# A change to a kernel

A Trainium2 kernel in Tile for eight cores. Each change is traced through the code before it is run; then its result is given, and at the end why.

## The inputs

From the reference program:

~~~python
D_MODEL = 2048
BATCH = 1
SEQ = 512
DEPTH = 1
A_HEADS = 8
A_HEAD_DIM = 64
A_WIDTH = A_HEADS * 2 * A_HEAD_DIM
B_HEADS = 8
B_HEAD_DIM = 128
B_WIDTH = B_HEADS * B_HEAD_DIM
B_GROUPS = ((128, 1), (512, 4), (2048, 16))
C_WIDTH = 1024
C_CONV = 3
N_BRANCH = 3
Q_BLOCK = 128
N_ALIBI = A_HEADS + len(B_GROUPS) * B_HEADS
RMS_EPS = 1e-6
SPLIT_SIZES = ([A_WIDTH] * 4
               + [B_WIDTH] * (3 * len(B_GROUPS))
               + [B_WIDTH]
               + [C_WIDTH] * 4
               + [N_BRANCH * D_MODEL])
N_IN = int(sum(SPLIT_SIZES))
SPLIT_POINTS = [int(v) for v in np.cumsum(SPLIT_SIZES)[:-1]]
kernel_name = "hybrid_diffattn_dilated_shortconv_gated_merge"
_drawn_inputs = setup_float32
def setup_float32(seed: int = 0) -> dict:
    key = jax.random.key(0)
    ks = jax.random.split(key, 16)
    f32 = jnp.float32
    nrm = lambda k, shape, s: (jax.random.normal(k, shape, f32) * s).astype(f32)
    return {
        "x": nrm(ks[0], (BATCH, SEQ, D_MODEL), 1.0),
        "norm_g": 1.0 + nrm(ks[1], (DEPTH, D_MODEL), 0.02),
        "w_in": nrm(ks[2], (DEPTH, D_MODEL, N_IN), D_MODEL ** -0.5),
        "gate_b": nrm(ks[3], (DEPTH, N_BRANCH * D_MODEL), 0.02),
        "lambda_q1": nrm(ks[4], (DEPTH, A_HEAD_DIM), 0.1),
        "lambda_k1": nrm(ks[5], (DEPTH, A_HEAD_DIM), 0.1),
        "lambda_q2": nrm(ks[6], (DEPTH, A_HEAD_DIM), 0.1),
        "lambda_k2": nrm(ks[7], (DEPTH, A_HEAD_DIM), 0.1),
        "subln_g": 1.0 + nrm(ks[8], (DEPTH, 2 * A_HEAD_DIM), 0.02),
        "conv_w": nrm(ks[9], (DEPTH, C_CONV, C_WIDTH), C_CONV ** -0.5),
        "w_branch_a": nrm(ks[10], (DEPTH, A_WIDTH, D_MODEL), A_WIDTH ** -0.5),
        "w_branch_b": nrm(ks[11], (DEPTH, B_WIDTH, D_MODEL), B_WIDTH ** -0.5),
        "w_branch_c": nrm(ks[12], (DEPTH, C_WIDTH, D_MODEL), C_WIDTH ** -0.5),
        "w_out": nrm(ks[13], (DEPTH, D_MODEL, D_MODEL), D_MODEL ** -0.5),
        "final_g": 1.0 + nrm(ks[14], (D_MODEL,), 0.02),
    }
def setup_float32(seed=0):
    import zlib
    import numpy as np
    out = dict(_drawn_inputs(seed))
    spreads = {}
    factors = {'norm_g': 3.526,
     'gate_b': 8.0,
     'lambda_q1': 2.884,
     'lambda_k1': 7.938,
     'lambda_q2': 8.0,
     'lambda_k2': 3.275,
     'subln_g': 8.0,
     'final_g': 2.784}
    for name, (base, spread) in spreads.items():
        noise = np.random.default_rng([zlib.crc32(name.encode()), seed]).standard_normal(out[name].shape)
        drawn = base * np.exp(spread * noise) if base else spread * noise
        out[name] = __import__('jax').numpy.asarray(drawn.astype(out[name].dtype))
    for name, factor in factors.items():
        out[name] = (out[name] * factor).astype(out[name].dtype)
    return out
def setup_inputs():
    return {k: jnp.asarray(v).astype(jnp.bfloat16) for k, v in setup_float32(0).items()}
~~~

## The kernel

This version passes the check below. Lines that stand in the diff are not repeated here, as marked.

~~~python
import math
import numpy as np
import concourse.bass as bass
import concourse.tile as tile
from concourse import mybir
BF = mybir.dt.bfloat16
F32 = mybir.dt.float32
ALU = mybir.AluOpType
AF = mybir.ActivationFunctionType
AX = mybir.AxisListType
S = 512
D = 2048
KT = 16
EPS = 1e-6
BIG = 1.0e32
GROUPS = [list(range(8))]
# ... lines 17 to 22 stand in the diff
        "w_branch_c": (None, None, c8),
        "w_out": (None, None, c8),
        "final_g": (c8,),
    }
def _tables():
    p = np.arange(128)[:, None]
    u = np.arange(512)[None, :]
    da = (p + 384 - u).astype(np.float32)
    da = np.where(da >= 0, da, BIG).astype(np.float32)
    u = np.arange(515)[None, :]
    d1 = (4 * p + 3 - u).astype(np.float32)
    d1 = np.where((d1 >= 0) & (d1 <= 128), d1, BIG).astype(np.float32)
    j = np.arange(128)[None, :]
    d2 = np.where(p >= j, 4.0 * (p - j), BIG).astype(np.float32)
    d3 = np.where((p >= j) & ((p - j) % 4 == 0), 4.0 * (p - j), BIG).astype(np.float32)
    dist = np.concatenate([da, d1, d2, d3], axis=1)
    sl = (2.0 ** (-8.0 * np.arange(1, 33) / 32)).astype(np.float32)
    slopes = np.zeros((8, 128, 4), np.float32)
    for c in range(8):
        for i, n in enumerate((c, 8 + c, 16 + c, 24 + c)):
            slopes[c, :, i] = -sl[n]
    return dist, slopes
def kernel(tc: tile.TileContext, ins: dict, outs: list) -> None:
    nc = tc.nc
    out = outs[0]
    x = ins["x"]
    w_in = ins["w_in"]
    dist_np, slopes_np = _tables()
    dist_d = nc.inline_tensor(dist_np, name="alibi_dist")
    slope_d = nc.inline_tensor(slopes_np, name="alibi_slope")
# ... lines 53 to 63 stand in the diff
        tc.tile_pool(name="big", bufs=1) as bp,
        tc.tile_pool(name="ov", bufs=1) as ov,
        tc.tile_pool(name="tmp", bufs=2) as tp,
        tc.tile_pool(name="acc", bufs=6, space=bass.MemoryType.PSUM) as pacc,
        tc.tile_pool(name="ptp", bufs=2, space=bass.MemoryType.PSUM) as ptp,
        tc.manual_schedule(engines={mybir.EngineType.PE, mybir.EngineType.SP}),
    ):
        wz = cp.tile([128, 512], BF, name="wz")
        nc.vector.memset(wz[:], 1.0)
        warm = ptp.tile([128, 512], F32, tag="tp", name="warm")
        for _ in range(7):
            nc.tensor.matmul(warm[:], wz[:, 0:128], wz[:], start=True, stop=True)
        identf = cp.tile([128, 128], F32, name="identf")
        nc.gpsimd.memset(identf[:], 1.0)
        nc.gpsimd.affine_select(
# ... lines 79 to 106 stand in the diff
            return wt
        def gload(b):
            pair = []
            for h in range(2):
                wt = wp.tile([128, 8, 256], BF, tag="w", name="wgt")
                nc.sync.dma_start(out=wt[:], in_=wsrc(G0 + 2048 * b, 8 * h, 8 * h + 8, n=256))
                pair.append(wt)
# ... lines 114 to 121 stand in the diff
        for i, n in enumerate(("lambda_q1", "lambda_k1", "lambda_q2", "lambda_k2")):
            nc.sync.dma_start(out=lam4[:, i, :], in_=ins[n][0:1, :].to_broadcast([128, 64]))
        gfin = cp.tile([128, 256], BF, name="gfin")
        nc.sync.dma_start(out=gfin[:], in_=ins["final_g"][:].unsqueeze(0).to_broadcast([128, 256]))
        dist = cp.tile([128, 512 + 515 + 256], F32, name="dist")
        nc.sync.dma_start(out=dist[:], in_=dist_d[:, :])
        nc.sync.dma_start(out=wvm[:, :, 0, :], in_=wsrc(B0 + 1024 * 5, 0, KT))
        nc.sync.dma_start(out=wvm[:, :, 1, :], in_=wsrc(B0 + 1024 * 8, 0, KT))
# ... lines 130 to 139 stand in the diff
            wt = wp.tile([128, 8, 256], BF, tag="w", name="wbr")
            nc.sync.dma_start(out=wt[:], in_=ins[n][0].rearrange("(ko p) c -> p ko c", p=128))
            wbr[b] = wt
        wo = []
        for h in range(2):
            wt = wp.tile([128, 8, 256], BF, tag="w", name="wot")
            nc.sync.dma_start(
# ... lines 147 to 152 stand in the diff
            nc.gpsimd.dma_start(
# ... lines 154 to 186 stand in the diff
            nc.vector.tensor_tensor(rsplit[:, 1, :], rstd[:], rsplit[:, 0, :], ALU.subtract)
            for h in range(2):
                nc.vector.tensor_tensor(
                    diag[:, h, :, :], ident[:].unsqueeze(1).to_broadcast([128, 4, 128]),
                    rsplit[:, h, :].unsqueeze(2).to_broadcast([128, 4, 128]), ALU.mult,
                )
        rbc = cp.tile([128, S], F32, name="rbc")
        rstd4 = cp.tile([128, 4], F32, name="rstd4")
        def bcast_rstd():
            prs = ptp.tile([128, 512], F32, tag="tp", name="prs")
            for h in range(2):
                nc.tensor.matmul(
                    prs[:], wz[:, 0:128], diag[:, h, :, :].rearrange("p t s -> p (t s)"), start=h == 0, stop=h == 1
                )
            nc.scalar.copy(rbc[:], prs[:])
        def col_rstd():
            rsel = tp.tile([128, 4, 128], F32, tag="t2", bufs=6, name="rsel")
            nc.vector.tensor_tensor(
                rsel[:], rbc[:].rearrange("p (i t) -> p t i", t=4),
# ... lines 206 to 241 stand in the diff
                ljunk = tp.tile([128, 64], F32, tag="ljunk", name="ljunk")
                nc.vector.tensor_tensor_reduce(
                    ljunk[:], lam4[:, 2 * i, :], lam4[:, 2 * i + 1, :], 1.0, 0.0, ALU.mult, ALU.add, lw[:, i:i + 1]
                )
            le = cp.tile([128, 2], F32, name="le")
            nc.scalar.activation(le[:], lw[:], AF.Exp)
            lam_init = 0.8 - 0.6 * math.exp(-0.3 * 0)
            nc.vector.tensor_sub(nlam[:], le[:, 1:2], le[:, 0:1])
            nc.vector.tensor_scalar(nlam[:], nlam[:], -lam_init, None, ALU.add)
            for i, (a, b) in enumerate(((0, 512), (512, 1027), (1027, 1155), (1155, 1283))):
                nc.gpsimd.tensor_scalar(dist[:, a:b], dist[:, a:b], slope[:, i:i + 1], None, ALU.mult)
        bias = dist
        vn = bp.tile([128, 4, 256], BF, name="vn")
        vm = bp.tile([128, 4, 256], BF, name="vm")
        def vproj(dst, T, rows, w, r):
# ... lines 257 to 263 stand in the diff
        qs, ks = [], []
        sb = 128 ** -0.5
        perm = lambda ap: ap.rearrange("p (i t) -> p t i", t=4)
        thg = bp.tile([128, 2, 3, S], BF, name="thg")
        def gate_out(acc, b, dt):
            z = tp.tile([128, S], F32, tag="t2", bufs=6, name="zg")
            nc.vector.tensor_tensor(z[:], acc[:], rbc[:], ALU.mult)
            nc.scalar.activation(
                thg[:, dt, b, :], z[:], AF.Tanh, scale=0.5, bias=gb_half[:, 2 * b + dt:2 * b + dt + 1]
            )
        def q_out(acc, g):
            q = bp.tile([128, 4, 128], BF, name=f"qb{g}")
            nc.vector.scalar_tensor_tensor(q[:], perm(acc[:]), sb, perm(rbc[:]), ALU.mult, ALU.mult)
            qs.append(q)
        def k_out(acc, g):
            k = bp.tile([128, 4, 128], BF, name=f"kb{g}")
            if g == 0:
                nc.vector.tensor_tensor(k[:].rearrange("p a b -> p (a b)"), acc[:], rbc[:], ALU.mult)
            else:
                nc.vector.tensor_tensor(k[:], perm(acc[:]), perm(rbc[:]), ALU.mult)
            ks.append(k)
# ... lines 285 to 291 stand in the diff
        q_out(acc1[2], 1)
        k_out(acc1[3], 1)
        col_rstd()
        gate_consts()
        gate_out(acc1[4], 0, 0)
        gate_out(acc1[5], 0, 1)
        for dt in range(2):
# ... lines 299 to 305 stand in the diff
        q_out(plain_proj(w_bq2), 2)
        k_out(plain_proj(w_bk2), 2)
        for T in range(4):
            vproj(vn, T, slice(128 * T, 128 * T + 128), wvn, rstd)
        late_consts()
        for t in range(4):
            vproj(vm, t, slice(t, S, 4), wvm, rstd4)
        steps = {}
        slot = [0]
        def at(k, fn):
            steps.setdefault(k, []).append(fn)
        def tick():
            for fn in steps.pop(slot[0], []):
                fn()
            slot[0] += 1
        def proj(wt, c0=0):
            acc = pacc.tile([128, S], F32, tag="acc", name="pj")
            for ko in range(KT):
# ... lines 324 to 330 stand in the diff
            z = tp.tile([128, S], F32, tag="t2", bufs=6, name="z_" + name)
            nc.vector.tensor_tensor(z[:], acc[:], rbc[:], ALU.mult)
            th = tp.tile([128, S], F32, tag="t2", bufs=6, name="th_" + name)
            nc.scalar.activation(th[:], z[:], AF.Tanh, scale=0.5)
            r = bp.tile([128, S], BF, name="silu_" + name)
            at(slot[0], lambda: nc.vector.scalar_tensor_tensor(r[:], th[:], 1.0, z[:], ALU.add, ALU.mult))
            return r
        yb = bp.tile([128, S], BF, name="yb")
        ya = bp.tile([128, S], BF, name="ya")
        yc = bp.tile([128, S], BF, name="yc")
        st_b = {}
        sil = {}
        def b_scores(t):
            p1 = pacc.tile([128, 512], F32, tag="acc", name="s1")
            nc.tensor.matmul(p1[:], qs[0][:, t, :], ks[0][:].rearrange("p a b -> p (a b)"), start=True, stop=True)
            p2 = pacc.tile([128, 256], F32, tag="acc", name="s2")
            nc.tensor.matmul(p2[:, 0:128], qs[1][:, t, :], ks[1][:, t, :], start=True, stop=True)
            nc.tensor.matmul(p2[:, 128:256], qs[2][:, t, :], ks[2][:, t, :], start=True, stop=True)
            sc = tp.tile([128, 768], F32, tag="sc", name="sc")
            mx = tp.tile([128, 8], F32, tag="mx", bufs=4, name="mx")
            nc.vector.tensor_tensor_reduce(
                sc[:, 0:512], p1[:], bias[:, 512 + 3 - t:1024 + 3 - t], 1.0, -3.0e38, ALU.add, ALU.max, mx[:, 0:1]
            )
            nc.vector.tensor_tensor_reduce(
                sc[:, 512:768], p2[:], bias[:, 1027:1283], 1.0, mx[:, 0:1], ALU.add, ALU.max, mx[:, 1:2]
            )
            nc.vector.tensor_scalar(mx[:, 2:3], mx[:, 1:2], -1.0, None, ALU.mult)
            pb = tp.tile([128, 768], BF, tag="pb", bufs=4, name="pb")
            nc.scalar.activation(pb[:], sc[:], AF.Exp, bias=mx[:, 2:3], accum_out=mx[:, 3:4])
            st_b[t] = pb, mx
        def b_norm(t):
            pb, mx = st_b[t]
            nc.vector.reciprocal(mx[:, 4:5], mx[:, 3:4])
            nc.vector.tensor_scalar(pb[:], pb[:], mx[:, 4:5], None, ALU.mult)
            st_b[t] = pb
        spans = [(0, 128), (0, 128)] + [(32 * j, min(32 * j + 64, 128)) for j in range(4)]
        offs = [sum(q1 - q0 for q0, q1 in spans[:n]) for n in range(7)]
        def b_trans(t):
            pT = ptp.tile([128, offs[6]], F32, tag="tp", name="pT")
            for n, (q0, q1) in enumerate(spans):
                j = (n + 4) % 6
                nc.tensor.matmul(
                    pT[:, offs[n]:offs[n + 1]], st_b[t][:, 128 * j:128 * j + 128], ident[:, q0:q1], start=True, stop=True
                )
            pts = tp.tile([128, 512], BF, tag="pts", name="pts")
            nc.scalar.copy(pts[:, 0:offs[6]], pT[:])
            st_b[t] = pts
        def b_pv(t):
            pts = st_b[t]
            po = pacc.tile([128, 128], F32, tag="acc", name="po")
            for n, (q0, q1) in enumerate(spans):
                lhs = vn[:, n - 2, 128:256] if n >= 2 else vm[:, t, 128 * n:128 * n + 128]
                nc.tensor.matmul(po[:, q0:q1], lhs, pts[:, offs[n]:offs[n + 1]], start=n == 0, stop=n == 5)
            ob = tp.tile([128, 128], F32, tag="ob4", bufs=4, name="ob4")
            nc.scalar.copy(ob[:], po[:])
            st_b[t] = ob
        def b_out():
            for t in range(4):
                nc.vector.scalar_tensor_tensor(
                    yb[:, t:S:4], st_b[t][:], 0.5, sil["bz"][:, t:S:4], ALU.mult, ALU.mult
                )
        st_a = {}
        qk = {}
        def a_scores(T):
            n = 128 * (T + 1)
            pbs = []
            for m in range(2):
                ps = pacc.tile([128, 512], F32, tag="acc", name="sa")
                nc.tensor.matmul(
                    ps[:, 0:n], qk["q"][64 * m:64 * m + 64, 128 * T:128 * T + 128], qk["k"][64 * m:64 * m + 64, 0:n],
                    start=True, stop=True,
                )
                sc = tp.tile([128, 768], F32, tag="sc", name="sca")
                mx = tp.tile([128, 8], F32, tag="mx", bufs=4, name="mxa")
                nc.vector.tensor_tensor_reduce(
                    sc[:, 0:n], ps[:, 0:n], bias[:, 384 - 128 * T:512], 1.0, -3.0e38, ALU.add, ALU.max, mx[:, 0:1]
                )
                nc.vector.tensor_scalar(mx[:, 1:2], mx[:, 0:1], -1.0, None, ALU.mult)
                pb = tp.tile([128, 768], BF, tag="pb", bufs=4, name="pa")
                nc.scalar.activation(pb[:, 0:n], sc[:, 0:n], AF.Exp, bias=mx[:, 1:2], accum_out=mx[:, 2:3])
                pbs.append((pb, mx))
            st_a[T] = pbs
        def a_norm(T):
            n = 128 * (T + 1)
            (p1, m1), (p2, m2) = st_a[T]
            nc.vector.reciprocal(m1[:, 3:4], m1[:, 2:3])
            nc.vector.reciprocal(m2[:, 3:4], m2[:, 2:3])
            nc.vector.tensor_tensor(m2[:, 3:4], m2[:, 3:4], nlam[:], ALU.mult)
            nc.vector.tensor_scalar(p1[:, 0:n], p1[:, 0:n], m1[:, 3:4], None, ALU.mult)
            nc.vector.scalar_tensor_tensor(p1[:, 0:n], p2[:, 0:n], m2[:, 3:4], p1[:, 0:n], ALU.mult, ALU.add)
            st_a[T] = p1
        def a_trans(T):
            n = 128 * (T + 1)
            pT = ptp.tile([128, 768], BF, tag="tp", name="pTa")
            for j in range(T + 1):
                nc.tensor.transpose(pT[:, 128 * j:128 * j + 128], st_a[T][:, 128 * j:128 * j + 128], ident[:])
            pts = tp.tile([128, 512], BF, tag="pts", name="ptsa")
            nc.scalar.copy(pts[:, 0:n], pT[:, 0:n])
            st_a[T] = pts
        def a_pv(T):
            pts = st_a[T]
            po = pacc.tile([128, 128], F32, tag="acc", name="poa")
            for j in range(T + 1):
                nc.tensor.matmul(po[:], pts[:, 128 * j:128 * j + 128], vn[:, j, 0:128], start=j == 0, stop=j == T)
            st = tp.tile([128, 2], F32, tag="st", name="st")
            osq = tp.tile([128, 128], F32, tag="osq", name="osq")
            nc.scalar.activation(osq[:], po[:], AF.Square, accum_out=st[:, 0:1])
            nc.vector.tensor_scalar(st[:, 0:1], st[:, 0:1], 1.0 / 128, EPS, ALU.mult, ALU.add)
            nc.gpsimd.tensor_tensor(st[:, 1:2], st[:, 0:1], mhalf[:, 0:1], ALU.pow)
            st_a[T] = po, st
        def a_rms(T):
            po, st = st_a[T]
            on = tp.tile([128, 128], BF, tag="on", name="on")
            nc.vector.tensor_scalar(on[:], po[:], st[:, 1:2], None, ALU.mult)
            st_a[T] = on
        def a_out(T):
            oT = ptp.tile([128, 128], BF, tag="tp", name="oT")
            nc.tensor.transpose(oT[:], st_a[T][:], ident[:])
            nc.vector.scalar_tensor_tensor(
                ya[:, 128 * T:128 * T + 128], oT[:], subg[:], sil["az"][:, 128 * T:128 * T + 128], ALU.mult, ALU.mult
            )
        for t in range(4):
            at(t, lambda t=t: b_scores(t))
            at(t + 1, lambda t=t: b_norm(t))
            at(t + 2, lambda t=t: b_trans(t))
            at(t + 3, lambda t=t: b_pv(t))
        for T, k in enumerate((5, 6, 7, 9)):
            at(k, lambda T=T: a_scores(T))
            at(k + 1, lambda T=T: a_norm(T))
            at(k + 3, lambda T=T: a_trans(T))
            at(k + 4, lambda T=T: a_pv(T))
            at(k + 5, lambda T=T: a_rms(T))
            at(k + 6, lambda T=T: a_out(T))
        yall = {
            "b": ov.tile([128, 8, S], BF, name="yall_b", offset=0),
# ... lines 466 to 473 stand in the diff
            replica_groups=GROUPS, sems=13,
            shared_outs=[yall[n][:] for n in "bac"] + [m[:] for m in mgs + mg3] + [f[:] for f in fins],
        ) as cc:
            sems = list(cc.sems)
            def gather(dst, src, pat):
                recv = sems.pop(0)
                inc = cc.remote_dma_broadcast_einops(
                    dst.rearrange(pat[0]), src.rearrange(pat[1]), remote_sem=recv, repeat="R p f -> S p R f"
                )
                cc.wait_inc(recv, inc, acquire=[dst])
            ypat = ("p r f -> p r f", "p f -> p f")
            acc = proj(w_ak)
            ka = bp.tile([128, S], BF, name="ka")
            nc.vector.tensor_tensor(ka[:], acc[:], rbc[:], ALU.mult)
            acc = proj(w_aq)
            qa = bp.tile([128, S], BF, name="qa")
            nc.vector.scalar_tensor_tensor(qa[:], acc[:], 0.125, rbc[:], ALU.mult, ALU.mult)
            qk["q"], qk["k"] = qa, ka
            sil["bz"] = silu2(w_bz, "bz")
            sil["az"] = silu2(w_az, "az")
            at(slot[0], b_out)
            at(slot[0], lambda: gather(yall["b"][:], yb[:], ypat))
            upad = bp.tile([128, S + 2], F32, name="upad")
            nc.vector.memset(upad[:, 0:2], 0.0)
            acc = proj(w_c[1])
            ccs = tp.tile([128, S], F32, tag="t2", bufs=6, name="ccs")
            nc.vector.tensor_tensor(ccs[:], acc[:], rbc[:], ALU.mult)
            acc = proj(w_c[2])
            cxs = tp.tile([128, S], F32, tag="t2", bufs=6, name="cxs")
# ... lines 503 to 511 stand in the diff
            cbs = tp.tile([128, S], F32, tag="t2", bufs=6, name="cbs")
            nc.vector.tensor_tensor(cbs[:], acc[:], rbc[:], ALU.mult)
            nc.vector.tensor_tensor(yc[:], cbs[:], cv[:], ALU.mult)
            while steps:
                tick()
            gather(yall["a"][:], ya[:], ypat)
            gather(yall["c"][:], yc[:], ypat)
            def gate2(T):
                rows = slice(128 * T, 128 * T + 128)
                acc = pacc.tile([128, 2, 128], F32, tag="acc", name="g2")
# ... lines 522 to 528 stand in the diff
                nc.vector.tensor_tensor(
                    z[:], acc[:], rbc[:, rows].unsqueeze(1).to_broadcast([128, 2, 128]), ALU.mult
                )
                for dt in range(2):
                    nc.scalar.activation(
                        thg[:, dt, 2, rows], z[:, dt, :], AF.Tanh, scale=0.5, bias=gb_half[:, 4 + dt:5 + dt]
                    )
            mg = {}
            def branch(T, dt):
                if dt == 0:
                    mg[T] = tp.tile([128, 2, 128], BF, tag="mg", bufs=4, name="mg")
                rows = slice(128 * T, 128 * T + 128)
                acc = pacc.tile([128, 3, 128], F32, tag="acc", name="br")
                for b in (1, 0, 2):
                    for r in range(8):
                        nc.tensor.matmul(
                            acc[:, b, :], wbr[b][:, r, 128 * dt:128 * dt + 128],
                            yall["abc"[b]][:, r, rows], start=r == 0, stop=r == 7,
                        )
                gm = tp.tile([128, 3, 128], F32, tag="t2", bufs=6, name="gm")
                nc.vector.scalar_tensor_tensor(gm[:], thg[:, dt, :, rows], 1.0, acc[:], ALU.add, ALU.mult)
                nc.vector.tensor_tensor(gm[:, 0, :], gm[:, 0, :], gm[:, 1, :], ALU.add)
                nc.vector.tensor_tensor(mg[T][:, dt, :], gm[:, 0, :], gm[:, 2, :], ALU.add)
                if T == 3:
                    gather(mg3[dt][:], mg[T][:, dt, :], ypat)
                elif dt == 1:
                    gather(mgs[T][:], mg[T][:], ("p r a s -> p r (a s)", "p a s -> p (a s)"))
            def project(T):
                pk = tp.tile([128, 132], F32, tag="pk", bufs=4, name="pk")
                nc.vector.memset(pk[:, 128:132], EPS / (8 if T >= 2 else 16))
                parts = 2 if T >= 2 else 1
                n = 256 // parts
                accs = [pacc.tile([128, n], F32, tag="acc", name="wo_acc") for h in range(parts)]
                col = [slice(n * h, n * h + n) for h in range(parts)]
# ... lines 563 to 569 stand in the diff
                            nc.tensor.matmul(
                                acc[:], lhs, wo[ko // 8][:, ko % 8, cs],
                                start=dt == 0 and r == 0 and T < 2, stop=dt == 1 and r == 7,
# ... lines 573 to 579 stand in the diff
                        pk[:, n * h // 2:n * (h + 1) // 2].bitcast(BF), accs[h][:], 0.5, gfin[:, col[h]], ALU.mult, ALU.mult
                    )
                def squares(h):
                    vj = tp.tile([128, n], F32, tag="t2", bufs=6, name="vj")
                    nc.scalar.activation(
                        vj[:], accs[h][:], AF.Square, scale=0.5 * D ** -0.5, accum_out=pk[:, 128 + h:129 + h]
                    )
                scaled(0)
                if T == 3:
                    gather(fins[3][:, :, 0:64], pk[:, 0:64], ypat)
                squares(parts - 1)
                if parts == 2:
                    scaled(1)
                    squares(0)
                if T == 3:
                    gather(fins[3][:, :, 64:132], pk[:, 64:132], ypat)
                else:
                    gather(fins[T][:], pk[:], ypat)
            obs = [ob0] + [ov.tile([128, 8, 256], BF, name=f"ob{T}", offset=16384 + 4096 * T) for T in range(1, 4)]
            rst = {}
            def final_a(T):
                fs = tp.tile([128, 4], F32, tag="fs", bufs=4, name="fs")
                nc.vector.tensor_reduce(fs[:, 0:1], fins[T][:, :, 128:131], AX.XY, ALU.add)
                if T < 2:
                    nc.gpsimd.tensor_tensor(fs[:, 1:2], fs[:, 0:1], mhalf[:, 0:1], ALU.pow)
                else:
                    nc.scalar.activation(fs[:, 2:3], fs[:, 0:1], AF.Sqrt)
                    nc.vector.reciprocal(fs[:, 1:2], fs[:, 2:3])
                rst[T] = fs
            def final_b(T, chunks):
                for r0, r1, act in chunks:
                    o, f = obs[T][:, r0:r1, :], fins[T][:, r0:r1, 0:128].bitcast(BF)
                    if act:
                        nc.scalar.activation(o, f, AF.Copy, scale=rst[T][:, 1:2])
                    else:
                        nc.vector.tensor_scalar(o, f, rst[T][:, 1:2], None, ALU.mult)
                    nc.sync.dma_start(
                        out=out[0, 128 * T:128 * T + 128, 256 * r0:256 * r1], in_=o.rearrange("p r c -> p (r c)")
                    )
# ... lines 619 to 625 stand in the diff
                branch(0, 0)
                branch(0, 1)
                branch(1, 0)
                branch(1, 1)
                gate2(2)
                project(0)
                branch(2, 0)
                final_a(0)
                project(1)
                final_b(0, ((0, 4, 0), (4, 8, 0)))
                branch(2, 1)
                final_a(1)
                final_b(1, ((0, 4, 0), (4, 8, 0)))
                gate2(3)
                preload_sqrt()
                branch(3, 0)
                branch(3, 1)
                project(2)
                project(3)
                final_a(2)
                final_b(2, ((0, 4, 0), (4, 8, 0)))
                final_a(3)
                final_b(3, ((0, 2, 0), (2, 5, 0), (5, 8, 1)))
~~~

## The check

Each version is built for the chip and then run in the instruction-level simulator with its race detector on. The run must end, and the outputs must be finite and agree with the reference within bounds. A version can fail by a data race, a semaphore race, a deadlock, NaN or inf, wrong values, a read of memory that it has not written, or a refusal by the build. The simulator fills memory that was never written with NaN and refuses most reads of bytes that still belong to an earlier tile. Tile gives a tile its slot at its first write; tiles of one tag take their slots in the order in which the code first writes them, while other ready work may be reordered; a deadlock over slots is found when the kernel is built.

## Change 1, to the kernel above

~~~diff
--- before.py
+++ after.py
@@ -17,6 +17,8 @@
 def input_shard_spec():
     c8 = ("core_a", "core_b", "hbm")
     return {
+        "x": (None, None, c8),
+        "norm_g": (None, c8),
         "conv_w": (None, None, c8),
         "w_branch_a": (None, None, c8),
         "w_branch_b": (None, None, c8),
@@ -53,11 +55,13 @@
     pid_s = nc.sync.partition_id()
     pid_g = nc.gpsimd.partition_id()
     pid_a = nc.scalar.partition_id()
+    pid_t = nc.tensor.partition_id()
     A0 = 0
     B0 = 4096
     BZ = 4096 + 9216
     C0 = BZ + 1024
     G0 = C0 + 4096
+    M0 = 32896
     with (
         tc.tile_pool(name="const", bufs=1) as cp,
         tc.tile_pool(name="wts", bufs=14) as wp,
@@ -79,28 +83,34 @@
             out=identf[:], in_=identf[:], compare_op=ALU.is_equal, fill=0.0, base=0, pattern=[[-1, 128]],
             channel_multiplier=1,
         )
-        small = cp.tile([32, 128], BF, name="small")
-        nc.vector.memset(small[:], 0.0)
-        nc.scalar.dma_start(out=small[0:16, :], in_=ins["norm_g"][0].rearrange("(r c) -> r c", c=128))
-        nc.scalar.dma_start(out=small[22:25, :], in_=ins["conv_w"][0])
-        nc.scalar.dma_start(out=small[25:26, :], in_=ins["subln_g"][:, :])
-        small2 = cp.tile([32, 128], BF, name="small2")
-        nc.vector.memset(small2[:], 0.0)
         ident = cp.tile([128, 128], BF, name="ident")
         nc.vector.tensor_copy(ident[:], identf[:])
-        xs = ov.tile([128, 4, D], BF, name="xs", offset=0)
+        xs = cp.tile([128, 4, 256], BF, name="xs")
         xv = x[0].rearrange("(t p) d -> p t d", p=128)
+        gs = cp.tile([2, 128], BF, name="gs")
+        small = cp.tile([4, 128], BF, name="small")
+        for T in range(4):
+            (nc.sync if T % 2 else nc.scalar).dma_start(out=xs[:, T, :], in_=xv[:, T, :])
+        nc.scalar.dma_start(out=gs[:], in_=ins["norm_g"][0].rearrange("(r c) -> r c", c=128))
         def wsrc(off, k0, k1, n=128):
             return w_in[0, 128 * k0:128 * k1, bass.ds(pid_s * n + off, n)].rearrange("(ko p) c -> p ko c", p=128)
+        def wrot(eng, pid, off, i, j0, j1, n=128):
+            r = (pid + i) & 7
+            return w_in[0, bass.ds(r * 256 + 128 * j0, 128 * (j1 - j0)), bass.ds(pid * n + off, n)].rearrange(
+                "(j p) c -> p j c", p=128
+            )
         ph1 = [B0 + 1024 * j for j in (0, 1, 3, 4)]
-        wg0 = [wp.tile([128, 8, 256], BF, tag="w", name="wgt") for h in range(2)]
-        w1 = [wp.tile([128, KT, 128], BF, tag="w", name="wt") for o in ph1]
-        for k0, k1 in ((0, 2), (2, 4), (4, 6), (6, 8), (8, 12), (12, 16)):
-            for a, b in {0: ((0, 2),), 2: ((2, 4),), 4: ((4, 8),), 6: ((8, 12),), 8: ((12, 16),)}.get(k0, ()):
-                nc.sync.dma_start(out=xs[:, :, 128 * a:128 * b], in_=xv[:, :, 128 * a:128 * b])
-            nc.sync.dma_start(out=wg0[k0 // 8][:, k0 % 8:k0 % 8 + k1 - k0, :], in_=wsrc(G0, k0, k1, n=256))
-            for i, o in enumerate(ph1):
-                nc.sync.dma_start(out=w1[i][:, k0:k1, :], in_=wsrc(o, k0, k1))
+        wg0 = [wp.tile([128, 4, 2, 256], BF, tag="w", name="wgt") for h in range(2)]
+        w1 = [wp.tile([128, 8, 2, 128], BF, tag="w", name="wt") for o in ph1]
+        def wphase(i, j0, j1):
+            nc.sync.dma_start(out=wg0[i // 4][:, i % 4, j0:j1, :], in_=wrot(nc.sync, pid_s, G0, i, j0, j1, n=256))
+            for m, o in enumerate(ph1):
+                e, p = (nc.sync, pid_s) if m < 2 or i > 0 else (nc.scalar, pid_a)
+                e.dma_start(out=w1[m][:, i, j0:j1, :], in_=wrot(e, p, o, i, j0, j1))
+        wphase(0, 0, 2)
+        for j in range(2):
+            for i in range(1, 8):
+                wphase(i, j, j + 1)
         def wload(off):
             wt = wp.tile([128, KT, 128], BF, tag="w", name="wt")
             nc.sync.dma_start(out=wt[:], in_=wsrc(off, 0, KT))
@@ -114,8 +124,8 @@
             return pair
         wg1 = gload(1)
         w_bq2, w_bk2 = wload(B0 + 1024 * 6), wload(B0 + 1024 * 7)
-        wvn = ov.tile([128, KT, 2, 128], BF, name="wvn", offset=32768)
-        wvm = ov.tile([128, KT, 2, 128], BF, name="wvm", offset=40960)
+        wvn = ov.tile([128, KT, 2, 128], BF, name="wvn", offset=M0)
+        wvm = ov.tile([128, KT, 2, 128], BF, name="wvm", offset=M0 + 8192)
         nc.sync.dma_start(out=wvn[:, :, 0, :], in_=wsrc(A0 + 2048, 0, KT))
         nc.sync.dma_start(out=wvn[:, :, 1, :], in_=wsrc(B0 + 2048, 0, KT))
         lam4 = cp.tile([128, 4, 64], BF, name="lam4")
@@ -130,10 +140,6 @@
         w_ak, w_aq = wload(A0 + 1024), wload(A0)
         w_bz, w_az = wload(BZ), wload(A0 + 3072)
         w_c = {j: wload(C0 + 1024 * j) for j in (1, 2, 0, 3)}
-        xr = cp.tile([128, 4, 256], BF, name="xr")
-        nc.sync.dma_start(
-            out=xr[:], in_=x[0, :, bass.ds(pid_s * 256, 256)].rearrange("(t p) d -> p t d", p=128)
-        )
         wg2 = gload(2)
         wbr = {}
         for b, n in ((1, "w_branch_b"), (0, "w_branch_a"), (2, "w_branch_c")):
@@ -147,6 +153,10 @@
                 out=wt[:], in_=ins["w_out"][0, 1024 * h:1024 * h + 1024, :].rearrange("(ko p) c -> p ko c", p=128)
             )
             wo.append(wt)
+        nc.gpsimd.dma_start(out=small[0:3, :], in_=ins["conv_w"][0])
+        nc.gpsimd.dma_start(out=small[3:4, :], in_=ins["subln_g"][:, :])
+        small2 = cp.tile([32, 128], BF, name="small2")
+        nc.vector.memset(small2[:], 0.0)
         slope = cp.tile([128, 4], F32, name="slope")
         nc.gpsimd.dma_start(out=slope[:], in_=slope_d[bass.ds(pid_g, 1), :, :].rearrange("o p f -> (o p) f"))
         for b in range(3):
@@ -154,33 +164,24 @@
                 out=small2[2 * b:2 * b + 2, :],
                 in_=ins["gate_b"][0, bass.ds(pid_g * 256 + b * 2048, 256)].rearrange("(r c) -> r c", c=128),
             )
-        pc = ptp.tile([128, 512], BF, tag="tp", name="pc")
-        nc.tensor.transpose(pc[:, 0:32], small[:], ident[0:32, 0:32])
-        cols = cp.tile([128, 32], F32, name="cols")
-        nc.vector.tensor_copy(cols[:], pc[:, 0:32])
-        subg = cp.tile([128, 1], F32, name="subg")
-        nc.vector.tensor_scalar(subg[:], cols[:, 25:26], 0.5 * 0.8, None, ALU.mult)
         mhalf = cp.tile([128, 4], F32, name="mhalf")
-        nc.vector.memset(mhalf[:], -0.5)
-        xT = ov.tile([128, KT, S], BF, name="xT", offset=16384)
-        ss = cp.tile([128, 4, 4], F32, name="ss")
+        gcol = cp.tile([128, 2], F32, name="gcol")
+        xo = [ov.tile([128, 512 + 8 * j], BF, name=f"xo{j}", offset=2048 * j) for j in range(2)]
+        xTj = [
+            ov.tile([128, 8, 512], BF, name="xT0", offset=16384), ov.tile([128, 8, 520], BF, name="xT1", offset=24576)
+        ]
         acc1 = [pacc.tile([128, S], F32, tag="acc", name=f"acc1_{i}") for i in range(6)]
-        def xpose(ko):
-            pt = ptp.tile([128, 512], BF, tag="tp", name="pt")
-            for T in range(4):
-                nc.tensor.transpose(pt[:, 128 * T:128 * T + 128], xs[:, T, 128 * ko:128 * ko + 128], ident[:])
-            nc.vector.tensor_scalar(xT[:, ko, :], pt[:], cols[:, ko:ko + 1], None, ALU.mult)
-        def stats(c):
-            for T in range(4):
-                junk = tp.tile([128, 512], BF, tag="t2", bufs=6, name="junk")
-                nc.scalar.activation(junk[:], xs[:, T, 512 * c:512 * c + 512], AF.Square, accum_out=ss[:, T, c:c + 1])
+        def xt(ko, rows=slice(0, S)):
+            return xTj[ko % 2][:, ko // 2, rows]
         sst = cp.tile([128, 4], F32, name="sst")
         rstd = cp.tile([128, 4], F32, name="rstd")
         rsplit = cp.tile([128, 2, 4], BF, name="rsplit")
         diag = tp.tile([128, 2, 4, 128], BF, tag="t2", bufs=6, name="diag")
         def row_stats():
-            nc.vector.tensor_reduce(sst[:], ss[:], AX.X, ALU.add)
-            nc.vector.tensor_scalar(sst[:], sst[:], 1.0 / D, EPS, ALU.mult, ALU.add)
+            nc.vector.tensor_reduce(
+                sst[:], xTj[1][:, :, 512:520].bitcast(F32).rearrange("p r t -> p t r"), AX.X, ALU.add
+            )
+            nc.vector.tensor_scalar(sst[:], sst[:], EPS, None, ALU.add)
             nc.gpsimd.tensor_tensor(rstd[:], sst[:], mhalf[:], ALU.pow)
         def row_diag():
             nc.vector.tensor_copy(rsplit[:, 0, :], rstd[:])
@@ -206,36 +207,64 @@
                 identf[:].unsqueeze(1).to_broadcast([128, 4, 128]), ALU.mult,
             )
             nc.vector.tensor_reduce(rstd4[:], rsel[:], AX.X, ALU.add)
-        def mm1(i, ko):
-            w = w1[i][:, ko, :] if i < 4 else wg0[ko // 8][:, ko % 8, 128 * (i - 4):128 * (i - 3)]
-            nc.tensor.matmul(acc1[i][:], w, xT[:, ko, :], start=ko == 0, stop=ko == KT - 1)
+        def mm1(m, i, j, rhs):
+            w = w1[m][:, i, j, :] if m < 4 else wg0[i // 4][:, i % 4, j, 128 * (m - 4):128 * (m - 3)]
+            nc.tensor.matmul(acc1[m][:], w, rhs, start=i == 0 and j == 0, stop=i == 7 and j == 1)
+        order1 = (4, 5, 0, 1, 2, 3)
+        cols = cp.tile([128, 4], F32, name="cols")
+        subg = cp.tile([128, 1], F32, name="subg")
         phase1 = tc.manual_schedule(engines={mybir.EngineType.DVE, mybir.EngineType.Activation})
-        with phase1:
-            xpose(0)
-            xpose(1)
-            order1 = (4, 5, 0, 1, 2, 3)
-            for ko in range(12):
-                for i in order1:
-                    mm1(i, ko)
-                xpose(ko + 2)
-                if ko in (3, 4, 6, 8):
-                    stats((3, 4, 6, 8).index(ko))
-                if ko == 8:
-                    row_stats()
-                if ko == 10:
-                    row_diag()
-            xpose(14)
-            xpose(15)
+        with tc.collective(replica_groups=GROUPS, sems=2, shared_outs=[t[:] for t in xTj]) as cc, phase1:
+            nc.vector.memset(mhalf[:], -0.5)
+            pts = [ptp.tile([128, 520], BF, tag="tp", name="pt") for j in range(2)]
+            for T in range(4):
+                for j in range(2):
+                    nc.tensor.transpose(
+                        pts[j][:, 128 * T:128 * T + 128], xs[:, T, 128 * j:128 * j + 128], ident[:]
+                    )
+                if T == 2:
+                    nc.tensor.transpose(pts[0][:, 512:514], gs[:], ident[0:2, 0:2])
+                    nc.vector.tensor_copy(gcol[:], pts[0][:, 512:514])
+                junk = tp.tile([128, 256], BF, tag="t2", bufs=6, name="junk")
+                nc.scalar.activation(
+                    junk[:], xs[:, T, :], AF.Square, scale=D ** -0.5,
+                    accum_out=xo[1][:, 512 + 2 * T:514 + 2 * T].bitcast(F32),
+                )
+            for j in range(2):
+                nc.vector.tensor_scalar(xo[j][:, 0:512], pts[j][:, 0:512], gcol[:, j:j + 1], None, ALU.mult)
+            for j in range(2):
+                recv = cc.sems[j]
+                inc = cc.remote_dma_broadcast_einops(
+                    xTj[j][:], xo[j][:], remote_sem=recv, repeat="R p f -> S p R f"
+                )
+                cc.wait_inc(recv, inc, acquire=[xTj[j][:]])
+            for j in range(2):
+                for m in order1:
+                    mm1(m, 0, j, xo[j][:, 0:512])
+            def other(i, j):
+                return xTj[j][:, bass.ds(rot[i], 1), 0:512].rearrange("p o s -> p (o s)")
+            rot = [nc.tensor.snap((pid_t + i) & 7, min_val=0, max_val=7) for i in range(8)]
+            for i in range(1, 8):
+                for m in order1:
+                    mm1(m, i, 0, other(i, 0))
+            row_stats()
+            row_diag()
+            for i in range(1, 4):
+                for m in order1:
+                    mm1(m, i, 1, other(i, 1))
             bcast_rstd()
-            for i in range(6):
-                for ko in range(12, KT):
-                    mm1(i, ko)
+            for m in range(6):
+                for i in range(4, 8):
+                    mm1(m, i, 1, other(i, 1))
         nlam = cp.tile([128, 1], F32, name="nlam")
         gb_half = cp.tile([128, 6], F32, name="gb_half")
         def gate_consts():
             pc2 = ptp.tile([128, 512], BF, tag="tp", name="pc2")
             nc.tensor.transpose(pc2[:, 0:32], small2[:], ident[0:32, 0:32])
             nc.vector.tensor_scalar(gb_half[:], pc2[:, 0:6], 0.5, None, ALU.mult)
+            nc.tensor.transpose(pc2[:, 32:36], small[:], ident[0:4, 0:4])
+            nc.vector.tensor_copy(cols[:], pc2[:, 32:36])
+            nc.vector.tensor_scalar(subg[:], cols[:, 3:4], 0.5 * 0.8, None, ALU.mult)
         def late_consts():
             lw = cp.tile([128, 2], F32, name="lw")
             for i in range(2):
@@ -257,7 +286,7 @@
             pv = pacc.tile([128, 256], F32, tag="acc", name="pv")
             for ko in range(KT):
                 nc.tensor.matmul(
-                    pv[:], xT[:, ko, rows], w[:, ko, :, :].rearrange("p a b -> p (a b)"),
+                    pv[:], xt(ko, rows), w[:, ko, :, :].rearrange("p a b -> p (a b)"),
                     start=ko == 0, stop=ko == KT - 1,
                 )
             nc.scalar.activation(dst[:, T, :], pv[:], AF.Copy, scale=r[:, T:T + 1])
@@ -285,7 +314,7 @@
         def plain_proj(wt):
             acc = pacc.tile([128, S], F32, tag="acc", name="pj")
             for ko in range(KT):
-                nc.tensor.matmul(acc[:], wt[:, ko, :], xT[:, ko, :], start=ko == 0, stop=ko == KT - 1)
+                nc.tensor.matmul(acc[:], wt[:, ko, :], xt(ko), start=ko == 0, stop=ko == KT - 1)
             return acc
         q_out(acc1[0], 0)
         k_out(acc1[1], 0)
@@ -299,7 +328,7 @@
             acc = pacc.tile([128, S], F32, tag="acc", name="pj")
             for ko in range(KT):
                 nc.tensor.matmul(
-                    acc[:], wg1[ko // 8][:, ko % 8, 128 * dt:128 * dt + 128], xT[:, ko, :],
+                    acc[:], wg1[ko // 8][:, ko % 8, 128 * dt:128 * dt + 128], xt(ko),
                     start=ko == 0, stop=ko == KT - 1,
                 )
             gate_out(acc, 1, dt)
@@ -324,7 +353,7 @@
                 if ko % 8 == 0:
                     tick()
                 w = wt[ko // 8][:, ko % 8, c0:c0 + 128] if isinstance(wt, list) else wt[:, ko, :]
-                nc.tensor.matmul(acc[:], w, xT[:, ko, :], start=ko == 0, stop=ko == KT - 1)
+                nc.tensor.matmul(acc[:], w, xt(ko), start=ko == 0, stop=ko == KT - 1)
             return acc
         def silu2(wt, name):
             acc = proj(wt)
@@ -466,8 +495,8 @@
             "a": ov.tile([128, 8, S], BF, name="yall_a", offset=8192),
             "c": bp.tile([128, 8, S], BF, name="yall_c"),
         }
-        mgs = [ov.tile([128, 8, 2, 128], BF, name=f"mgall{T}", offset=32768 + 4096 * T) for T in range(3)]
-        mg3 = [ov.tile([128, 8, 128], BF, name=f"mgall3{h}", offset=32768 + 4096 * 3 + 2048 * h) for h in range(2)]
+        mgs = [ov.tile([128, 8, 2, 128], BF, name=f"mgall{T}", offset=M0 + 4096 * T) for T in range(3)]
+        mg3 = [ov.tile([128, 8, 128], BF, name=f"mgall3{h}", offset=M0 + 4096 * 3 + 2048 * h) for h in range(2)]
         fins = [bp.tile([128, 8, 132], F32, name=f"fin{T}") for T in range(4)]
         ob0 = bp.tile([128, 8, 256], BF, name="ob0")
         with tc.collective(
@@ -503,9 +532,9 @@
             nc.vector.tensor_tensor(cxs[:], acc[:], rbc[:], ALU.mult)
             nc.vector.tensor_tensor(upad[:, 2:S + 2], ccs[:], cxs[:], ALU.mult)
             cv = tp.tile([128, S], F32, tag="t2", bufs=6, name="cv")
-            nc.vector.tensor_scalar(cv[:], upad[:, 2:S + 2], cols[:, 24:25], None, ALU.mult)
-            nc.vector.scalar_tensor_tensor(cv[:], upad[:, 1:S + 1], cols[:, 23:24], cv[:], ALU.mult, ALU.add)
-            nc.vector.scalar_tensor_tensor(cv[:], upad[:, 0:S], cols[:, 22:23], cv[:], ALU.mult, ALU.add)
+            nc.vector.tensor_scalar(cv[:], upad[:, 2:S + 2], cols[:, 2:3], None, ALU.mult)
+            nc.vector.scalar_tensor_tensor(cv[:], upad[:, 1:S + 1], cols[:, 1:2], cv[:], ALU.mult, ALU.add)
+            nc.vector.scalar_tensor_tensor(cv[:], upad[:, 0:S], cols[:, 0:1], cv[:], ALU.mult, ALU.add)
             scz = silu2(w_c[3], "cz")
             acc = proj(w_c[0])
             nc.vector.scalar_tensor_tensor(cv[:], cv[:], 0.5, scz[:], ALU.mult, ALU.mult)
@@ -522,7 +551,7 @@
                 for dt in range(2):
                     for ko in range(KT):
                         nc.tensor.matmul(
-                            acc[:, dt, :], wg2[ko // 8][:, ko % 8, 128 * dt:128 * dt + 128], xT[:, ko, rows],
+                            acc[:, dt, :], wg2[ko // 8][:, ko % 8, 128 * dt:128 * dt + 128], xt(ko, rows),
                             start=ko == 0, stop=ko == KT - 1,
                         )
                 z = tp.tile([128, 2, 128], F32, tag="t2", bufs=6, name="zg2")
@@ -563,7 +592,7 @@
                 for dt in range(2):
                     for acc, cs in zip(accs, col):
                         if dt == 0 and T >= 2:
-                            nc.tensor.matmul(acc[:], ident[:], xr[:, T, cs], start=True, stop=False)
+                            nc.tensor.matmul(acc[:], ident[:], xs[:, T, cs], start=True, stop=False)
                         for r in range(8):
                             ko = 2 * r + dt
                             lhs = mgs[T][:, r, dt, :] if T < 3 else mg3[dt][:, r, :]
@@ -573,7 +602,7 @@
                             )
                 if T < 2:
                     v = tp.tile([128, 256], F32, tag="t2", bufs=6, name="v")
-                    nc.vector.tensor_tensor(v[:], accs[0][:], xr[:, T, :], ALU.add)
+                    nc.vector.tensor_tensor(v[:], accs[0][:], xs[:, T, :], ALU.add)
                     accs = [v]
                 def scaled(h):
                     nc.vector.scalar_tensor_tensor(
@@ -619,7 +648,7 @@
             def preload_sqrt():
                 one = cp.tile([128, 1], F32, name="one")
                 nc.scalar.activation(one[:], mhalf[:, 0:1], AF.Sqrt, scale=-1.0)
-            nc.vector.tensor_scalar(xr[:], xr[:], 2.0, None, ALU.mult)
+            nc.vector.tensor_scalar(xs[:], xs[:], 2.0, None, ALU.mult)
             with tc.manual_schedule():
                 gate2(0)
                 gate2(1)
~~~

### Trace

1. Hunks in order.
- Spec: `x` and `norm_g` become per-core shards, 256 columns each.
- Registers: `pid_t` on the tensor queue; `M0 = 32896`.
- Head: `xs` becomes [128,4,256] in `cp`; new `gs`; `small` becomes [4,128]; weights load through `wrot`/`wphase`, with `wg0` and `w1` reshaped.
- `wvn`, `wvm`, `mgs`, `mg3` move to `M0`; `xr` is removed; `small` loads from gpsimd.
- Full `xT` becomes `xTj[0..1]`, with send buffers `xo[0..1]`.
- Phase 1 becomes a collective with two semaphores, rotated matmuls and statistics carried in the payload.
- Readers: `xt(...)` replaces `xT`, columns of `cols` are renumbered, `xs` replaces `xr`.

2. Is the `ov` layout free of overlap? `xT0` is 8·512·2 = 8192 bytes, 16384 to 24576. `xT1` is 8·520·2 = 8320, 24576 to 32896, which is `M0`. `wvn` ends at 41088 and `wvm` at 49280. `mgs[2]` ends at M0+12288, and `mg3` ends at M0+16384 = 49280. `xo0` is 1024 bytes at 0; `xo1` is 1040 bytes at 2048. Only tiles of different lifetimes overlap: `xo` with `yall_b`, `xTj` with `ob1..3`, weights with `mgs` and `mg3`.

3. Does SBUF still fit? In bytes: wts 14·4096 = 57344; ov 49280; bp 55816 (fins 16896, yall_c 8192, thg 6144, q and k 6144, ob0 4096, vn and vm 4096, three silu 3072, y tiles 3072, ka and qa 2048, upad 2056). tp is 35088 (t2 12288, sc 6144, pb 6144, pk 2112, pts, ob4 and mg 2048 each, osq 1024, on 512, ljunk 512, small ones 208). cp is 12984. The sum is 210512, against about 212,800, so about 2,300 remain. Rounding fewer than twenty small tiles to 32 bytes costs about 400. The growth over the old code is 88 in cp and 128 in ov. It fits.

4. Is every weight written where it is read? `wphase(0, 0, 2)` fills i=0 for both j; the loop fills i=1..7 for j=0, then for j=1. The write `w1[m][:, i, j0:j1, :]` takes rows `r * 256 + 128 * j0` with r = (pid+i)&7. For pid=3, i=6, j=1: r=1, rows 384 to 511. `wg0[i // 4][:, i % 4, ...]` covers i 0..3 and 4..7. Each tile is 4096 bytes, the tag's size. The first-write order is still `wg0[0]`, `w1[0..3]`, `wg0[1]`, so the 14-slot rotation is unchanged, and nothing phase 1 needs sits behind a later blocked load on SP.

5. Does the matmul pair those rows with the right activations? `other(i, j)` reads slot `rot[i]` = (pid_t+i)&7, so slot 1, half 1 in the example. Slot S holds the sender's `xo[j]`, the transpose of shard columns 128j.., global column 256S+128j: 384. It agrees. For i=0 the core uses its own `xo[j][:, 0:512]`. Later `xt(ko)` picks half `ko % 2`, slot `ko // 2`, the same mapping.

6. Accumulation groups: `start=i == 0 and j == 0` is each bank's first matmul. The trips are (0,0), (0,1), (1..7,0), (1..3,1), then (4..7,1); stop falls on (7,1), the last. There are sixteen distinct trips per bank, each `acc1` tile in its own bank, so no group clears another's bits.

7. Do transposes and reads collide in PSUM? At T=2, `gs` goes to `pts[0][:, 512:514]`, DVE reads it, and T=3 then writes the same bank. Both accesses are of one tile, so Tile orders PE after the DVE copy. That copy depends only on earlier PE work, so no cycle. The Trainium skill's PSUM page says a 2-byte transpose writes whole words in pairs; two columns at byte 1024 are an even, aligned run. `pts` takes 1040 bytes, one bank; `warm` frees its slot by its own matmuls.

8. Statistics: `accum_out=xo[1][:, 512 + 2 * T:514 + 2 * T].bitcast(F32)` is one fp32 at byte 1024+4T, aligned. Four trips fill 512:520, and the scaling fills 0:512, so no unwritten byte is sent. Square with scale D^-0.5 gives a 256-column share of the mean. `row_stats` sums eight slots into [128,4] and adds EPS; dropping the 1/D multiply is right. `mhalf` is set before the `pow`.

9. Are arrivals waited for? `cc.wait_inc(recv, inc, acquire=[xTj[j][:]])` uses a separate semaphore for each half, so increments cannot be swapped. PE reads of half 0, the DVE reduction of half 1 and PE reads of half 1 come after their acquires. The dynamic slot read sits on the acquired tile. The sends precede every remote read in code on all cores, and a send needs only local `xo`; no core waits on another before sending except for readiness.

10. Could `bcast_rstd` deadlock? PE waits for `diag` from DVE, which needs half 1 and the gpsimd `pow`. None of these needs the later PE matmuls. `prs` takes a slot that `pts` frees after the scaling. Closed.

11. Is the slot slice legal? `xTj[j][:, bass.ds(rot[i], 1), 0:512].rearrange("p o s -> p (o s)")` merges an axis of count one whose step is 520 for j=1. A single element makes the step irrelevant; whether the builder agrees is not printed. Partitions come from dim 0. `rot` is bounded 0 to 7 by `min_val`/`max_val`. `wrot` relies on the range of `& 7`, also unseen.

12. Constants: `small` rows 0..2 are conv, row 3 is subln. They are transposed to `pc2[:, 32:36]` and copied to `cols`. Old columns 24, 23, 22 map to 2, 1, 0, and 25 to 3. `subg` is set in `gate_consts`, before `a_out`. `small2` is cleared before its DMAs and transposed whole.

13. Reuse: `yall_b` lands over `xo`, long after. `xo` is the source of a remote send; the second collective names `yall_b` in `shared_outs`, so peers wait for readiness, which must follow the release of `xo`. How a send's source read is recorded is not printed. `ob1` over `xT0` waits for `gate2(3)` on PE, which does not wait on that DVE write.

14. `xs` doubled by DVE follows its transposes and squares as tracked accesses; projections read it afterwards with the shape `xr` had.

15. Weighing: no line shows a fault. The riskiest access is the register-indexed read of `xTj` slots, closed by `cc.wait_inc(recv, inc, acquire=[xTj[j][:]])` and by the matching `(pid + i) & 7` on the weights. What remains is builder acceptance of the dynamic slices and the reuse of `xo`. The forecast is a pass.

Verdict before the run: it passes the check (chance of passing: 81 in 100).

### Result

The version produced NaN or inf.

~~~text
concourse.bass_interp.WorkerFailure: Worker process crashed during simulation: 8 (exit code 1)
Worker 8 raised bass_rust.NonfiniteError: xo1_294 has 1 nan elements, 0.0015024038461538462%
~~~

## Trying a fix

The message reports 1 NaN element in `xo1_294`, 0.0015024...%, which is 1/66560. The tile has 128·520 = 66560 bf16 elements, so it was counted as bf16. Both `xo[1]` ranges are written: 0:512 by the scaling, 512:520 by `accum_out=xo[1][:, 512 + 2 * T:514 + 2 * T].bitcast(F32)`. That line stores an fp32 sum in two bf16 places. Its low 16 bits are arbitrary mantissa: 254 of 65536 patterns read as bf16 NaN, and 512 sums give about two expected. The sum itself is likely finite. The change set this off by sending fp32 inside the bf16 tile `xo1`. `xT1` repeats the slip. A repair can hold both payloads as fp32 with bf16 views, as `pk` and `fins` do; an fp32 word is then judged by its upper half. Byte layout stays unchanged.

~~~diff
--- before.py
+++ after.py
@@ -167,11 +167,15 @@
         mhalf = cp.tile([128, 4], F32, name="mhalf")
         gcol = cp.tile([128, 2], F32, name="gcol")
-        xo = [ov.tile([128, 512 + 8 * j], BF, name=f"xo{j}", offset=2048 * j) for j in range(2)]
+        xo = [ov.tile([128, 512], BF, name="xo0", offset=0), ov.tile([128, 260], F32, name="xo1", offset=2048)]
         xTj = [
-            ov.tile([128, 8, 512], BF, name="xT0", offset=16384), ov.tile([128, 8, 520], BF, name="xT1", offset=24576)
+            ov.tile([128, 8, 512], BF, name="xT0", offset=16384), ov.tile([128, 8, 260], F32, name="xT1", offset=24576)
         ]
         acc1 = [pacc.tile([128, S], F32, tag="acc", name=f"acc1_{i}") for i in range(6)]
+        def xob(j):
+            return xo[1][:, 0:256].bitcast(BF) if j else xo[0][:]
+        def xtb(j):
+            return xTj[1][:].bitcast(BF) if j else xTj[0][:]
         def xt(ko, rows=slice(0, S)):
-            return xTj[ko % 2][:, ko // 2, rows]
+            return xtb(ko % 2)[:, ko // 2, rows]
         sst = cp.tile([128, 4], F32, name="sst")
         rstd = cp.tile([128, 4], F32, name="rstd")
@@ -180,5 +184,5 @@
         def row_stats():
             nc.vector.tensor_reduce(
-                sst[:], xTj[1][:, :, 512:520].bitcast(F32).rearrange("p r t -> p t r"), AX.X, ALU.add
+                sst[:], xTj[1][:, :, 256:260].rearrange("p r t -> p t r"), AX.X, ALU.add
             )
             nc.vector.tensor_scalar(sst[:], sst[:], EPS, None, ALU.add)
@@ -229,8 +233,8 @@
                 nc.scalar.activation(
                     junk[:], xs[:, T, :], AF.Square, scale=D ** -0.5,
-                    accum_out=xo[1][:, 512 + 2 * T:514 + 2 * T].bitcast(F32),
+                    accum_out=xo[1][:, 256 + T:257 + T],
                 )
             for j in range(2):
-                nc.vector.tensor_scalar(xo[j][:, 0:512], pts[j][:, 0:512], gcol[:, j:j + 1], None, ALU.mult)
+                nc.vector.tensor_scalar(xob(j), pts[j][:, 0:512], gcol[:, j:j + 1], None, ALU.mult)
             for j in range(2):
                 recv = cc.sems[j]
@@ -241,7 +245,7 @@
             for j in range(2):
                 for m in order1:
-                    mm1(m, 0, j, xo[j][:, 0:512])
+                    mm1(m, 0, j, xob(j))
             def other(i, j):
-                return xTj[j][:, bass.ds(rot[i], 1), 0:512].rearrange("p o s -> p (o s)")
+                return xtb(j)[:, bass.ds(rot[i], 1), 0:512].rearrange("p o s -> p (o s)")
             rot = [nc.tensor.snap((pid_t + i) & 7, min_val=0, max_val=7) for i in range(8)]
             for i in range(1, 8):
~~~

The send of half 1 now moves 260 fp32 words per partition. Words 0 to 255 pair finite bf16 values and words 256 to 259 hold finite sums, so no split sum remains. Sizes stay 1040 and 8320 bytes, so offsets and `M0` still hold. New risk lies in indexing a view after `bitcast`, with a register slice and with stride 4. The reuse of `xo` and the collective ordering are still unproven, because the run stopped before them. Chance of passing: 73 in 100.

The patched version passed the check.

The run confirms that all outputs are finite and agree with the reference, and that the register slice and the stride of 4 work on bitcast views; it was not run on a chip. The patch only quiets the check: the bytes, sizes and order stay as they were. It gives up no part of the change, and no other place needs mending. Tile and send became fp32 together, so neither was tested alone.

## Why change 1 failed

The deciding rule is that finiteness is judged in a bf16 or fp32 reading of the payload, not by what the bytes mean to their reader. It comes from the message's element count. The runs do not separate the tile's declared dtype from the dtype of the send, since the patch changed both.

The same bytes pass as fp32, and a NaN among the bf16 activations would have failed the patched version too, so the element was a low half. Before the change the sums stayed in `ss`, an F32 tile that was never sent.

On a chip the sums are copied unchanged and read back as fp32, so nothing is harmed and only the checker objects.

The trace in hindsight. Step 8 went wrong. It quoted the exact line and closed it with "aligned" and "no unwritten byte is sent". It tested placement, coverage and the mean's arithmetic, and never asked what the low half of an fp32 sum looks like in a tile declared BF, although the check lists NaN or inf among the failures.

The printed code showed a contrast: `pk`, which mixes fp32 sums with bf16 data, is declared F32 and bitcasts the bf16 part with `pk[:, n * h // 2:n * (h + 1) // 2].bitcast(BF)`. The change mixed them the other way round.

Step 15 inherited this and named builder acceptance of the dynamic slices and the reuse of `xo` as what remained. The failure reported is neither, and the patched version passed with both in place. The byte totals of steps 2 and 3 and the sixteen trips of step 6 hold.

To carry over. When a change packs fp32 values into a tile declared bf16 by bitcast, check whether each half-word is finite as bf16. A mixed payload declared and sent as F32, with bf16 views, avoids this, because a finite upper bf16 makes the whole word finite.
